# A change to a kernel

A Trainium2 kernel in Tile. Each change is traced through the code before it is run; then its result is given, and at the end why.

## The inputs

From the reference program:

~~~python
D_MODEL = 1024
BATCH = 1
SEQ = 2048
DEPTH = 1
CHUNK = 64
MEM_LEN = 256
FOX_HEADS = 8
FOX_HEAD_DIM = 64
FOX_WIDTH = FOX_HEADS * FOX_HEAD_DIM
POOL_WIDTH = D_MODEL - FOX_WIDTH
POOL_WINDOWS = (2, 4, 8, 16)
POOL_GROUPS = len(POOL_WINDOWS)
POOL_GROUP_DIM = POOL_WIDTH // POOL_GROUPS
IN_COLS = 3 * FOX_WIDTH + POOL_WIDTH + FOX_HEADS
MEM_HEADS = 4
MEM_HEAD_DIM = 128
MEM_WIDTH = MEM_HEADS * MEM_HEAD_DIM
D_FF = ((-(-8 * D_MODEL // 3) + 255) // 256) * 256
Q_BLOCK = 128
EPS = 1e-6
kernel_name = "fox_pool_hybrid_encoder"
_drawn_inputs = setup_inputs
def setup_inputs(seed: int = 0) -> dict:
    key = jax.random.key(seed)
    ks = jax.random.split(key, 24)
    f32 = jnp.float32
    D = D_MODEL
    def nrm(k, shape, fan_in):
        return jax.random.normal(k, shape, f32) * (fan_in ** -0.5)
    def gain(k, shape):
        return 1.0 + 0.05 * jax.random.normal(k, shape, f32)
    return {
        "x": jax.random.normal(ks[0], (BATCH, SEQ, D), f32),
        "mem": jax.random.normal(ks[1], (BATCH, MEM_LEN, D), f32),
        "g_mix": gain(ks[2], (DEPTH, D)),
        "w_in": nrm(ks[3], (DEPTH, D, IN_COLS), D),
        "b_forget": 3.0 + 0.5 * jax.random.normal(ks[4], (DEPTH, FOX_HEADS), f32),
        "g_q_fox": gain(ks[5], (DEPTH, FOX_HEAD_DIM)),
        "g_k_fox": gain(ks[6], (DEPTH, FOX_HEAD_DIM)),
        "w_pool": nrm(ks[7], (DEPTH, POOL_GROUPS, POOL_GROUP_DIM, POOL_GROUP_DIM), POOL_GROUP_DIM),
        "pool_scale": gain(ks[8], (DEPTH, POOL_WIDTH)),
        "w_out": nrm(ks[9], (DEPTH, D, D), D),
        "g_mem_q": gain(ks[10], (DEPTH, D)),
        "g_mem_kv": gain(ks[11], (DEPTH, D)),
        "w_mem_q": nrm(ks[12], (DEPTH, D, MEM_WIDTH), D),
        "w_mem_kv": nrm(ks[13], (DEPTH, D, 2 * MEM_WIDTH), D),
        "g_q_mem": gain(ks[14], (DEPTH, MEM_HEAD_DIM)),
        "g_k_mem": gain(ks[15], (DEPTH, MEM_HEAD_DIM)),
        "w_mem_out": nrm(ks[16], (DEPTH, MEM_WIDTH, D), MEM_WIDTH),
        "g_ffn": gain(ks[17], (DEPTH, D)),
        "w_gate_up": nrm(ks[18], (DEPTH, D, 2 * D_FF), D),
        "w_down": nrm(ks[19], (DEPTH, D_FF, D), D_FF),
    }
def setup_inputs(seed=0):
    import zlib
    import numpy as np
    out = dict(_drawn_inputs(seed))
    spreads = {}
    factors = {'g_q_fox': 6.075,
     'g_k_fox': 5.966,
     'g_mem_q': 8.0,
     'g_mem_kv': 8.0,
     'g_q_mem': 8.0,
     'g_k_mem': 8.0,
     'g_ffn': 8.0}
    for name, (base, spread) in spreads.items():
        noise = np.random.default_rng([zlib.crc32(name.encode()), seed]).standard_normal(out[name].shape)
        drawn = base * np.exp(spread * noise) if base else spread * noise
        out[name] = __import__('jax').numpy.asarray(drawn.astype(out[name].dtype))
    for name, factor in factors.items():
        out[name] = (out[name] * factor).astype(out[name].dtype)
    return out
~~~

## The kernel

This version passes the check below. Parts that the changes do not touch are left out, as marked.

~~~python
from contextlib import ExitStack
import concourse.bass as bass
import concourse.tile as tile
from concourse import mybir
from concourse.masks import make_identity
from concourse._compat import with_exitstack
F32 = mybir.dt.float32
F32R = mybir.dt.float32r
AF = mybir.ActivationFunctionType
ALU = mybir.AluOpType
AX = mybir.AxisListType
PSUM = bass.MemoryType.PSUM
DRAM = bass.MemoryType.DRAM
P = 128
S = 2048
D = 1024
KD = D // P
NT = S // P
H = 8
DH = 64
FOXW = H * DH
POOLW = D - FOXW
NG = 4
MEM = 256
MH = 4
MW = MH * P
# ... lines 27 to 30 left out
QKVF = 3 * FOXW + H
ZB = QKVF // 4
@with_exitstack
def block_kernel(ctx: ExitStack, tc: tile.TileContext, x, xT, memT, cols, rows, w_qkvf, w_p, w_pool, w_out,
                 w_mem_q, w_mem_kv, w_mem_out, w_gu, w_down, g_ffn_row, out):
# ... lines 36 to 38 left out
    act, dve, pool, pe, sp = nc.scalar, nc.vector, nc.gpsimd, nc.tensor, nc.sync
    def opened(stack, name, bufs=1, **kw):
        return stack.enter_context(tc.tile_pool(name=name, bufs=bufs, reuse_waits="tile", **kw))
    def f(ap):
        return ap.bitcast(F32)
    def sub_hi(lo, src, hi, eng=None):
        (eng or dve).tensor_tensor(out=lo, in0=src, in1=f(hi), op=ALU.subtract)
    def mm3(ps, st, mv, first, last, goes_on=False):
        (sh, sl), (mh, ml) = st, mv
# ... lines 48 to 50 left out
    def rsqrt(outp, ms, inv_n=None):
        if inv_n is not None:
            pool.tensor_scalar(out=ms, in0=ms, scalar1=inv_n, scalar2=EPS, op0=ALU.mult, op1=ALU.add)
        else:
            pool.tensor_scalar(out=ms, in0=ms, scalar1=EPS, scalar2=None, op0=ALU.add)
        n = ms.shape[-1]
        pool.tensor_tensor(out=outp, in0=ms, in1=mhalf[:, :n], op=ALU.pow)
    cst = opened(ctx, "cst")
    dr = opened(ctx, "dr", space=DRAM)
# ... lines 60 to 62 left out
    sp.dma_start(rowt[:], rows.partition_broadcast(P))
    g_mix, g_mem_q, g_mem_kv = (colt[:, 8 * i:8 * i + 8] for i in range(3))
    pscale, gq_mem, gk_mem = colt[:, 24:28], colt[:, 28:29], colt[:, 29:30]
    gqf, gkf, bfor = rowt[:, 0:64], rowt[:, 64:128], rowt[:, 128:136]
    pinv = rowt[:, 136:200].rearrange("p (g t) -> p g t", g=NG)
# ... lines 68 to 73 left out
    gffn = cst.tile([P, KD], F32, name="gffn")
    sp.dma_start(gffn[:], g_ffn_row.rearrange("(k p) -> p k", p=P))
    mhalf = cst.tile([P, 16], F32, name="mhalf")
    pool.memset(mhalf[:], -0.5)
    gqs = cst.tile([P, 2, DH], F32, name="gqs")
    dve.tensor_scalar(out=gqs[:, 0, :], in0=gqf, scalar1=-(DH ** -0.5), scalar2=None, op0=ALU.mult)
    dve.tensor_copy(gqs[:, 1, :], gkf)
    gqm = cst.tile([P, 1], F32, name="gqm")
# ... lines 82 to 88 stand in the diff
    mkvd = dr.tile([4, P, 1024], F32, name="mkvd")
    catT = [dr.tile([FOXW, 512], F32, name=f"catT{n}") for n in range(4)]
    poolT = [dr.tile([POOLW, 512], F32, name=f"poolT{n}") for n in range(4)]
    osum = {f"t{n}": dr.tile([P, 4, 512], F32, name=f"wo_t{n}") for n in range(1, 5)}
    h1d = [dr.tile([P, D], F32, name=f"h1d{n}") for n in range(NT)]
    h2d = [dr.tile([P, D], F32, name=f"h2d{n}") for n in range(NT)]
    xTk = xT.rearrange("(k p) t -> p k t", p=P)
    B = 256
    hps = ExitStack()
    hpa = opened(hps, "hpa")
    def slab(n, pl=None, dt=F32):
        n = ("qs", "kh", "kl", "cb")[n]
        return (pl or hpa).tile([P, S], dt, tag=n, name=n, bufs=1)
    pd = [dr.tile([P, NG, 512], F32, name=f"pd{n}") for n in range(4)]
    rstdd = [dr.tile([P, 4], F32, name=f"rstdd{n}") for n in range(4)]
    xstack, lstack = ExitStack(), ExitStack()
    zp = opened(lstack, "zp")
    jp = opened(lstack, "jp")
    xp = opened(xstack, "xp", side="right")
    class Slots:
        def __init__(self, pl, shape, name, n):
            self.pl, self.shape, self.name = pl, shape, name
            self.free = list(range(n))
        def take(self, dt):
            n = self.free.pop(0)
# ... lines 114 to 125 stand in the diff
        while len(xlow) > 4:
            xsl.free.append(xlow.pop(0))
        tiles = []
        for q in qs:
            n, raw = xsl.take(F32)
            sp.dma_start(raw[:], src[:, 2 * q:2 * q + 2, b * B:(b + 1) * B])
            tiles.append((n, raw))
        return tiles
    def x_split(tiles, part=None, qs=range(4)):
        for q in qs:
# ... lines 136 to 138 left out
            if part is not None:
                sq = part.v if q == 0 else zp.tile([P, 4, P], F32, tag="st", name="sq", bufs=4)[:].rearrange("p a c -> p (a c)")
# ... lines 141 to 143 left out
            m, lo = xsl.take(F32R)
            sub_hi(lo[:], raw[:], hi[:])
            xsl.free.append(n)
            xlow.append(m)
            tiles[q] = hi, lo
    def x_part(tiles, k):
        return tuple(t_[:, k % 2] for t_ in tiles[k // 2])
    def x_parts(tiles):
        return tuple(zip(*(x_part(tiles, k) for k in range(KD))))
    def split_gain(hi, lo, raw, gain):
        act.activation(hi, raw, AF.Copy, scale=gain)
        dve.scalar_tensor_tensor(out=lo, in0=raw, scalar=gain, in1=f(hi), op0=ALU.mult, op1=ALU.subtract)
    def split(hi, lo, raw, gain=None, eng=None):
        if gain is None:
            act.copy(hi, raw)
            sub_hi(lo, raw, hi, eng)
        else:
            split_gain(hi, lo, raw, gain)
    tt = lambda o, a_, b_, op, e_=dve: e_.tensor_tensor(out=o, in0=a_, in1=b_, op=op)
    cdr = cd[:].rearrange("(h i) t -> h (i t)", h=H)
    def load_values(h):
# ... lines 165 to 191 stand in the diff
        THIRDS = [slice(n * QKVF // 3, (n + 1) * QKVF // 3) for n in range(3)]
        def load_w_in(k):
            if k < KD - 1:
                w_raw[k] = wsl.take(F32)
                sp.dma_start(w_raw[k][1][:], w_qkvf[k * P:(k + 1) * P, :])
            else:
# ... lines 198 to 200 left out
        def split_w_in(k):
            whi[k] = wa.tile([P, QKVF], F32R, tag=f"wh{k}", name=f"wh{k}", bufs=1)
            wlo[k] = wsl.take(F32R)[1]
            if k < KD - 1:
                split(whi[k][:], wlo[k][:], w_raw[k][1][:], g_mix[:, k:k + 1])
                wsl.free.append(w_raw[k][0])
            else:
                for s, cs in zip(w_raw[k], THIRDS):
                    split(whi[k][:, cs], wlo[k][:, cs], s.t[:, :cs.stop - cs.start], g_mix[:, k:k + 1])
                    s.free()
# ... lines 211 to 213 left out
        def split_w_p(k):
            split(wph[k], wpl[k], wp_raw[k].v, g_mix[:, k:k + 1])
            wp_raw[k].free()
        def project_p(hs, ls, zs, ks, gs=range(NG)):
            per = NG // len(zs)
            for k, g in ([(k, g) for k in ks for g in range(NG)] if per == 1 else
                         [(k, g) for g in gs for k in ks]):
                mm3(zs[g // per][:, g % per], (wph[k][:, g * P:(g + 1) * P], wpl[k][:, g * P:(g + 1) * P]),
                    (hs[k], ls[k]), k == 0, k == KD - 1)
        msx2 = small([P, NT, 2], "msx2")
        msx = small([P, NT], "msx")
        rows_in = {}
        def load_rows(i):
            rows_in[i] = [Slot() for _ in range(2)]
            for a, s in enumerate(rows_in[i]):
                sp.dma_start(s.v, x[i * P:(i + 1) * P, a * TB:(a + 1) * TB])
        def square_rows(i):
            for a, s in enumerate(rows_in.pop(i)):
                act.activation(s.v, s.v, AF.Square, scale=1.0 / 32.0, accum_out=msx2[:, i, a:a + 1])
                s.free()
        def row_stats(T):
            qs_ = slice(4 * T, 4 * T + 4)
            tt(msx[:, qs_], msx2[:, qs_, 0], msx2[:, qs_, 1], ALU.add, pool)
            rsqrt(rstd[:, qs_], msx[:, qs_])
            sp.dma_start(rstdd[T][:], rstd[:, qs_])
        NB = S // B
        places = [slab(n, dt=F32R) for n in range(4)]
        for k in range(KD):
            wph[k], wpl[k] = (places[2 * c + k // 4][:, k % 4 * 512:(k % 4 + 1) * 512] for c in range(2))
        def keep_p(b, zs, i):
            st = stage("pst")
            st2 = st[:].rearrange("p a c -> p (a c)").rearrange("p (a c) -> p a c", a=2)
            if len(zs) == NG:
# ... lines 247 to 252 left out
        for q in range(4):
            xt += x_load(0, qs=(q,))
# ... lines 255 to 257 left out
        zs = [zpp.tile([P, 2, B], F32, tag="z", name="zp", bufs=4) for _ in range(NG)]
        for k in range(KD):
            if k % 2 == 0:
                x_split(xt, qs=(k // 2,))
# ... lines 262 to 265 left out
        stores = [keep_p(0, zs, i) for i in range(2)]
        xt = nxt_raw
        for b in range(1, NB):
            hs, ls = x_parts(xt)
            nxt_raw = x_load((b + 1) % NB)
            load_w_in(b)
# ... lines 272 to 286 stand in the diff
        row_stats(0)
        for s_ in stores:
            s_()
        def project(i, j, hs, ls, ns):
            zps = {n: zpp.tile([P, ZB], F32, tag="z", name="zps", bufs=4) for n in ns}
            ts = slice(j * P, (j + 1) * P)
            for n in ns:
                sl = slice(n * ZB, (n + 1) * ZB)
                for k in range(KD):
                    mm3(zps[n][:], (hs[k][:, ts], ls[k][:, ts]), (whi[k][:, sl], wlo[k][:, sl]), k == 0, k == KD - 1)
            return zps
        def scaled(i, zps):
            z = slab(i % 2)
            for n in zps:
                act.activation(z[:, n * ZB:(n + 1) * ZB], zps[n][:], AF.Copy, scale=rstd[:, i:i + 1])
            return z
        def normed_heads(i, z):
            vq = slab(3)
            vr = vq[:, :1024].bitcast(F32R).rearrange("p (h a d) -> p h a d", h=H, a=2)
            zv = z[:, 1024:1536].rearrange("p (h d) -> p h d", h=H)
            act.copy(vr[:, :, 0, :], zv)
            sub_hi(vr[:, :, 1, :], zv, vr[:, :, 0, :])
            sp.dma_start(vd[:, :, i, :].rearrange("h p c -> p h c"), vq[:, :1024].rearrange("p (h c) -> p h c", h=H))
            dve.tensor_tensor(out=fl[:, :, i], in0=z[:, 1536:1544], in1=bfor, op=ALU.add)
            qn = vq[:, 1024:]
            qf = qn.rearrange("p (h d) -> p h d", d=DH)
            act.activation(qn, z[:, :1024], AF.Square, scale=0.125)
            ms = small([P, 2 * H], "zms", 2)
            dve.tensor_reduce(out=ms[:], in_=qf, axis=AX.X, op=ALU.add)
            rq = small([P, 2 * H], "zrq", 2)
            rsqrt(rq[:], ms[:])
            return z, qn, rq
        def split_heads(z, qn, rq):
            qf = qn.rearrange("p (h d) -> p h d", d=DH)
            qa = qn.rearrange("p (a h d) -> p a h d", a=2, h=H)
            dve.tensor_tensor(out=qf, in0=z[:, :1024].rearrange("p (h d) -> p h d", d=DH),
# ... lines 323 to 329 stand in the diff
        def to_heads(i, zr, qs):
            for q in qs:
                st = stage("st")
                tp = tpp.tile([P, 4, P], F32, tag="tp", name="tp", bufs=3)
                for e in range(4):
# ... lines 335 to 341 stand in the diff
            sp.dma_start(raw.v.rearrange("p (g c) -> p g c", g=NG), w_pool.rearrange("g c d -> c g d"))
            wpool.extend(Slot(F32R) for _ in range(2))
            split(wpool[0].v, wpool[1].v, raw.v)
            raw.free()
        def window_load(g, T):
            if g == 0:
                rbs[T] = Slot()
                sp.dma_start(rbs[T].v, rstdd[T].rearrange("t q -> (t q)").partition_broadcast(P))
            s = Slot()
            sp.dma_start(s.t[:, HIS:], pd[T][:, g])
            return s
        quad = lambda v: v.rearrange("p (k c) -> p k c", k=4)
        def window(g, T, s):
            pT = s.t
            tt(quad(pT[:, HIS:]), quad(pT[:, HIS:]), rbs[T].v.rearrange("p (t q) -> p q t", q=4), ALU.mult)
            if g == NG - 1:
                rbs.pop(T).free()
            if T == 0:
                dve.memset(pT[:, :HIS], 0.0)
            else:
                dve.tensor_copy(pT[:, :HIS], tails[g][:])
            if T < NTB - 1:
                dve.tensor_copy(tails[g][:], pT[:, TB:])
            cur = s
            for st in range(g + 1):
                sh = 1 << st
                lead = 2 * sh - 1
                nx = Slot()
                tt(nx.t[:, lead:], cur.t[:, lead:], cur.t[:, lead - sh:HIS + TB - sh], ALU.add)
                if cur is not s:
                    cur.free()
                cur = nx
            if T == 0:
                fix = small([P, HIS], "fix")
                tt(fix[:], cur.t[:, HIS:2 * HIS], pinv[:, g], ALU.mult)
                tt(fix[:], fix[:], pT[:, HIS:2 * HIS], ALU.subtract)
            mixed = pT[:, HIS:]
            dve.scalar_tensor_tensor(out=mixed, in0=cur.t[:, HIS:], scalar=1.0 / (2 << g), in1=mixed,
                                     op0=ALU.mult, op1=ALU.subtract)
            if T == 0:
                dve.tensor_copy(pT[:, HIS:2 * HIS], fix[:])
            cur.free()
            mh, ml = Slot(F32R), Slot(F32R)
            split(mh.v, ml.v, mixed)
            s.free()
            return mh, ml
        def pooled(g, T, mx):
            ps = one_bank()
            gs = slice(g * P, (g + 1) * P)
            mm3(ps[:], (wpool[0].v[:, gs], wpool[1].v[:, gs]), tuple(m.v for m in mx), True, True)
            for m in mx:
                m.free()
            po = Slot()
            def rest():
                act.activation(po.v, ps[:], AF.Copy, scale=pscale[:, g:g + 1])
                pool.dma_start(poolT[T][g * P:(g + 1) * P, :], po.v)
                po.free()
            return rest
        def out_sums_load(n):
            k, cs = n // 2, slice(n % 2 * B, (n % 2 + 1) * B)
            r = [Slot() for _ in range(3)]
            for c in range(2):
                r0 = c * FOXW + k * P
                sp.dma_start(r[c].v.rearrange("p (a c) -> p a c", a=2),
                             w_out[r0:r0 + P, :].rearrange("p (a c) -> p a c", a=2)[:, :, cs])
            return r
        def out_sums(n, r):
            k, cs = n // 2, slice(n % 2 * B, (n % 2 + 1) * B)
            b11, b12 = r[0].v[:, :B], r[0].v[:, B:]
            b21, b22 = r[1].v[:, :B], r[1].v[:, B:]
            t3 = r[2].v[:, :B]
            tt(t3, b22, b12, ALU.subtract)
            tt(b12, b12, b11, ALU.subtract)
            tt(b22, b22, b12, ALU.subtract)
            tt(b21, b21, b22, ALU.subtract)
            for nm, v in (("t3", t3), ("t1", b12), ("t2", b22), ("t4", b21)):
                pool.dma_start(osum[nm][:, k, cs], v)
            for s in r:
                s.free()
        def cumulated():
            HN = H * NT
            sa, sb = Slot(), Slot()
            cp = [sa.t[:, n * HN:(n + 1) * HN] for n in range(4)] + [sb.t[:, :HN]]
            utri, e, mn = cp[:3]
            tots, car = (t_.rearrange("p (h i) -> p h i", h=H) for t_ in cp[3:])
            pool.affine_select(out=utri, in_=ones[:], pattern=[[1, P]], compare_op=ALU.is_ge, fill=0.0, base=0,
                               channel_multiplier=-1)
            pool.memset(cp[4], 0.0)
            yield
            flv = fl[:].rearrange("p h i -> p (h i)")
            dve.tensor_scalar(out=mn, in0=flv, scalar1=0.0, scalar2=None, op0=ALU.min)
            dve.scalar_tensor_tensor(out=e, in0=mn, scalar=2.0, in1=flv, op0=ALU.mult, op1=ALU.subtract)
            act.activation(e, e, AF.Exp)
            act.activation(e, e, AF.Ln, bias=ones[:, 0:1], scale=1.0)
            yield
            dve.tensor_tensor(out=e, in0=mn, in1=e, op=ALU.subtract)
            yield
            tot = one_bank()
            pe.matmul(tot[:, :HN], lhsT=ones[:], rhs=e, start=True, stop=True)
            dve.tensor_copy(cp[3], tot[:, :HN])
            for i in range(1, NT):
                pool.tensor_tensor(out=car[:, :, i:i + 1], in0=car[:, :, i - 1:i], in1=tots[:, :, i - 1:i], op=ALU.add)
            yield
            loc = one_bank()
            pe.matmul(loc[:, :HN], lhsT=utri, rhs=e, start=True, stop=True)
            dve.tensor_tensor(out=e, in0=loc[:, :HN], in1=cp[4], op=ALU.add)
            yield
            ctp = one_bank()
            pe.transpose(ctp[:, :P], e, ident[:])
            dve.tensor_copy(mn, ctp[:, :P])
# ... lines 452 to 476 stand in the diff
                if k == 0:
                    kvb[a, m] = zpp.tile([P, MW], F32, tag="z", name=f"kv{m}{a}", bufs=4)
# ... lines 479 to 489 stand in the diff
            for j in range(2):
# ... lines 491 to 543 stand in the diff
            for c in range(2):
                pe.matmul(ssp[:, m:m + 1], lhsT=mpart.v[:, c * B + m * P:c * B + (m + 1) * P], rhs=ones[:, 0:1], start=c == 0,
# ... lines 546 to 573 stand in the diff
        mks, msk = ([Slot() for _ in range(2)] for _ in range(2))
        heads_of = lambda v: v.rearrange("p (h d) -> p h d", h=MH)
        for m in range(2):
            act.activation(mks[m].v, kvb[0, m][:], AF.Copy, scale=mr[:, m:m + 1])
# ... lines 578 to 584 stand in the diff
        for m in range(2):
            ms = small([P, MH], "mkms", 2)
            dve.tensor_reduce(out=ms[:], in_=heads_of(msk[m].v), axis=AX.X, op=ALU.add)
            rk.append(small([P, MH], "mkr", 2))
            rsqrt(rk[m][:], ms[:], 1.0 / P)
        split_kv(12)
        kv(10)
        split_kv(13)
        kv(11)
        for m in range(2):
            tt(heads_of(mks[m].v), heads_of(mks[m].v), rk[m][:].unsqueeze(2).to_broadcast([P, MH, P]), ALU.mult)
        split_kv(14)
        kv(12)
        split_kv(15)
        kv(13)
        mkv = [kvp.tile([P, 1024], F32R, name=f"mkv{n}") for n in range(4)]
        mkh, mkl = (t_[:].rearrange("p (h m) -> p h m", h=MH) for t_ in mkv[:2])
        mvh, mvl = (t_[:].rearrange("p (m c) -> p m c", m=2) for t_ in mkv[2:])
        for m in range(2):
# ... lines 604 to 606 left out
            ms_ = slice(m * P, (m + 1) * P)
            split_gain(mkh[:, :, ms_], mkl[:, :, ms_], tp[:], gk_mem)
        for n in range(14, 16):
            kv(n)
        for n in range(2):
            pool.dma_start(mkvd[n], f(mkv[n][:]))
        for m in range(2):
# ... lines 614 to 627 stand in the diff
        sp.dma_start(raw, src[i // 4][:, i % 4 * P:(i % 4 + 1) * P].rearrange("(k p) t -> p k t", p=P))
    def load_first_pair():
        v = hp.tile([P, NT, P], F32R, tag="v", name="v", bufs=2)
        raw = [f(v[:, 4 * n:4 * n + 4]) for n in range(2)]
        lo = hp.tile([P, 4, P], F32R, tag="cm", name="x12l", bufs=3)
        hi = hp.tile([P, 4, P], F32R, tag="cm", name="x12h", bufs=3)
# ... lines 634 to 636 left out
        first_pair["x12"] = hi[:], lo[:]
        return raw
    def split_first_pair(raw):
        first_pair["raw"] = [r.rearrange("p k t -> p (k t)") for r in raw]
        for r, nm in zip(raw, ("x11", "x12")):
            hi, lo = first_pair[nm]
            act.copy(hi, r)
# ... lines 644 to 651 stand in the diff
        aps = opened(c0, "aps", space=PSUM)
        due = []
        def later(n, fn):
            due.append([n, fn])
        def tick():
            for e_ in due:
# ... lines 658 to 661 left out
        def score_items(unit):
            h, b = unit["u"]
            qs, kh, kl, cb, v = unit["head"]
            unit["l"] = l = tpool.tile([P, 4, 2], F32, tag="l", name="l", bufs=4)
            pool.memset(l[:], 0.0)
            unit["rows"] = []
            for q in range(4):
# ... lines 669 to 671 left out
                unit["rows"].append(s)
                cm = hp.tile([P, 512], F32, tag="cm", name="cm", bufs=3)
                w_ = (q + 1) * P
                pool.affine_select(out=cm[:, :w_], in_=cb[:, 512 * b:512 * b + w_], pattern=[[-1, w_]],
                                   compare_op=ALU.is_ge, fill=BIG, base=q * P, channel_multiplier=1)
                mx = tpool.tile([P, 5], F32, tag="mx", name="mx", bufs=8)
                for c in range(b + 1):
                    w = min(512, n - 512 * c)
                    wn = max(256, w)
                    cs = slice(512 * c, 512 * c + w)
                    ps = sps.tile([P, 512], F32, tag="s", name="sps", bufs=3)
                    for a, kk in enumerate((kh, kl)):
                        pe.matmul(ps[:, :wn], lhsT=qs[:, i * P:(i + 1) * P], rhs=kk[:, 512 * c:512 * c + wn],
                                  start=(a == 0), stop=(a == 1))
                    dve.tensor_tensor_reduce(out=s[:, cs], in0=ps[:, :w], in1=(cm[:, :w] if c == b else cb[:, cs]),
                                             scale=1.0, scalar=BIG, op0=ALU.add, op1=ALU.min, accum_out=mx[:, c:c + 1])
                    if c == b:
                        ng = mx[:, 4:5] if b else mx[:, 0:1]
                        if b:
                            later(3, lambda mx=mx, ng=ng: dve.tensor_reduce(out=ng, in_=mx[:, :b + 1], axis=AX.X,
                                                                             op=ALU.min))
                        def expo(s=s, l=l, q=q, ng=ng, n=n, g=0):
                            w2 = min(1024, n - 1024 * g)
                            sl = slice(1024 * g, 1024 * g + w2)
# ... lines 696 to 701 left out
        def inverse(unit):
            h, b = unit["u"]
            l = unit["l"]
            li = tpool.tile([P, 4], F32, tag="li", name="li", bufs=8)
# ... lines 706 to 709 left out
        def inverse_back(unit):
            h, b = unit["u"]
            unit["lb"] = lbs = tpool.tile([DH, 512], F32, tag="lbs", name="lbs", bufs=3)
            sp.dma_start(lbs[:], ld[4 * h + b].rearrange("t q -> (t q)").partition_broadcast(DH))
# ... lines 714 to 725 left out
        def value_items(unit):
# ... lines 727 to 732 left out
            def weighted(j, qa, ph, pl):
                for pm in (ph, pl):
# ... lines 735 to 743 left out
            for j in range(nk):
# ... lines 745 to 749 left out
                ph = tpool.tile([P, 512], F32R, tag="ph", name="ph", bufs=5)
                pl = tpool.tile([P, 512], F32R, tag="pl", name="pl", bufs=5)
                if qa < q0:
                    for t_ in (ph, pl):
                        pool.memset(f(t_[:, qa * P:q0 * P]), 0.0)
                sl = slice(q0 * P, 512)
                nchunk[0] += 1
                lag = LAG
                if nchunk[0] % SHARE == 0 and 0 < j < nk - 4:
                    lag += 2
                    pf = tpool.tile([P, 512], F32, tag="pf", name="pf", bufs=2)
                    act.copy(pf[:], tp[:])
                    pool.tensor_tensor(out=ph[:], in0=pf[:], in1=ones[:, 0:1].to_broadcast([P, 512]), op=ALU.mult)
                    sub_hi(pl[:], pf[:], ph[:], pool)
                else:
                    act.copy(ph[:, sl], tp[:, sl])
                    sub_hi(pl[:, sl], tp[:, sl], ph[:, sl])
                wait.append([lag, (j, qa, ph, pl)])
# ... lines 768 to 773 left out
        heads = {0: (*head0, v0)}
        units = [dict(u=(h, b)) for h in range(H) for b in range(NT // 4)]
        def halves(pl):
            t_ = [slab(n, pl, F32R) for n in range(4)]
            return [(t_[n // 4][:, n % 4 * 512:(n % 4 + 1) * 512], t_[2 + n // 4][:, n % 4 * 512:(n % 4 + 1) * 512])
                        for n in range(8)]
        def load_out_quarters():
            parts = halves(hpa)
            for n, (hi, lo) in enumerate(parts):
                ob[("b11", "b21")[n // 4], n % 4] = hi, lo
                def load(n=n, hi=hi, lo=lo):
                    raw = spool.tile([P, 512], F32, tag="s0", name="wor", bufs=4)
                    sp.dma_start(raw[:], w_out[n * P:(n + 1) * P, :512])
                    later(14, lambda: split(hi, lo, raw[:], eng=pool))
                later(4 + 4 * n, load)
        def load_out_sums():
            parts = halves(hpb)
            for c in range(4):
                nm = ("t2", "t1")[c // 2]
                raw = spool.tile([P, 1024], F32, tag="s1", name="wos", bufs=4)
                sp.dma_start(raw[:].rearrange("p (k c) -> p k c", k=2), osum[nm][:, 2 * (c % 2):2 * (c % 2) + 2])
                for n in range(2 * c, 2 * c + 2):
                    ob[nm, n % 4] = hi, lo = parts[n]
                    later(11 + 3 * n, lambda hi=hi, lo=lo, v=raw[:, n % 2 * 512:(n % 2 + 1) * 512]: split(hi, lo, v))
# ... lines 798 to 804 stand in the diff
                elif h + 1 == H and b == 3:
                    load_out_quarters()
                un["head"] = heads[h]
                yield from score_items(un)
            raw = load_first_pair()
            later(9, lambda: split_first_pair(raw))
# ... lines 811 to 814 left out
        with in_order(EN.DVE, EN.Activation, EN.SP):
            sg, vg = all_scores(), all_values()
            lead, more = 0, True
            while True:
                if more and lead < LEAD:
                    n = next(sg, None)
                    more = n is not None
                    lead += more
                else:
                    n = next(vg, None)
                    if n is None:
# ... lines 826 to 830 left out
    def turn(bank, src, n, hi, lo, gain=None):
        for q in range(0, n, 4):
# ... lines 833 to 835 left out
            if gain is None:
                act.copy(hi(q), tp[:])
                sub_hi(lo(q), tp[:], hi(q))
            else:
                act.activation(hi(q), tp[:], AF.Copy, scale=gain)
                dve.scalar_tensor_tensor(out=lo(q), in0=tp[:], scalar=gain, in1=f(hi(q)), op0=ALU.mult,
                                         op1=ALU.subtract)
    FT = 512
    hTd = [dr.tile([KD, P, FT], F32, name=f"hTd{n}") for n in range(S // FT)]
    actd = [[dr.tile([P, FT], F32, name=f"act{t}b{n}") for n in range(S // FT)] for t in range(NF)]
    SLABS = ("s2", "s1", "x11", "x12")
    NK = NF // 2
    wsum = [{f"t{n}": dr.tile([P, FT], F32, name=f"wt{n}k{k}") for n in range(1, 5)} for k in range(NK)]
    act_sum = [[{f"s{n}": dr.tile([P, FT], F32, name=f"as{n}k{k}p{p_}") for n in range(1, 5)} for k in range(NK)]
               for p_ in range(2)]
    late_d = {op: [dr.tile([P, FT], F32, name=f"{op}d{j}") for j in range(4)] for op in ("s3", "s4")}
    ops = {}
    def slab_op(op):
        n = SLABS.index(op)
        hi, lo = (slab(2 * (n % 2) + c, (hpa, hpb)[n // 2], F32R) for c in range(2))
        ops[op] = [(hi[:, j * FT:(j + 1) * FT], lo[:, j * FT:(j + 1) * FT]) for j in range(4)]
    def token_ops(ps_, j, raw, names, eng=dve):
# ... lines 858 to 861 left out
        def put(nm, v):
            if nm in names:
                split(*ops[nm][j], v)
            elif nm in late_d:
# ... lines 866 to 895 left out
        raw = pl.tile([P, KD, 2, P], F32, tag=tag, name="graw", bufs=2 if tag == "v" else 1)
# ... lines 897 to 944 left out
    def tile_place(i, pl):
        h1s[i] = (f(pair_place(7)[:]).rearrange("p a c -> p (a c)") if i % 6 == 2 else
                  pl.tile([P, D], F32, tag=f"h1{i % 6}", name="h1", bufs=1)[:])
# ... lines 948 to 958 left out
    def transposed(src, n, hi, lo, gain=None, bank=tp_bank):
# ... lines 960 to 1131 left out
    with mstack, ExitStack() as c0:
# ... lines 1133 to 1141 left out
        def weights_tm(pm, pTh, pTl, j):
            ts = slice(j * P, (j + 1) * P)
# ... lines 1144 to 1158 left out
        def mem_out(i, h1, mo, a):
            ts = slice((i % 2) * P, (i % 2 + 1) * P)
            as_ = slice(a * 512, (a + 1) * 512)
# ... lines 1162 to 1188 left out
        with in_order(EN.SP):
            pts, mod, wm = {}, {}, {}
# ... lines 1191 to 1193 left out
            for n in range(2, NT + 1):
# ... lines 1195 to 1215 left out
                if 0 <= i < NT:
                    if i % 2 == 0:
                        pts[i // 2] = [ptp.tile([P, MH, 2, B], F32R, tag=t, name=t, bufs=1) for t in ("pTh", "pTl")]
# ... lines 1219 to 1235 left out
                        wm[h, a] = hi, lo = [w4.tile([P, 512], F32R, name=f"wm{h}{a}{c}") for c in "hl"]
# ... lines 1237 to 1250 left out
            head = weight_ops(head_raw)
# ... lines 1252 to 1254 left out
    with hps, ExitStack() as c0:
# ... lines 1256 to 1316 left out
        def gate_up(ps_, between, follow, head, turned=0):
# ... lines 1318 to 1372 left out
        def down(ps_, between):
# ... lines 1374 to 1377 left out
            as_ = lambda nm: lambda k: act_sum[ps_][k][nm][:]
# ... lines 1379 to 1384 left out
            for n, (xs, wsrc, banks, begins, to) in enumerate(products):
# ... lines 1386 to 1399 left out
                def take(j, fresh):
                    o = outs[to][j]
                    dve.tensor_tensor(out=o, in0=ps[j], in1=o, op=ALU.add)
                    if not fresh or to == "21":
                        rows_, cs = place(j)
                        pool.dma_start(out[rows_, cs], o)
# ... lines 1406 to 1487 left out
def kernel(**inputs):
# ... lines 1489 to 1492 left out
    for name, a in _laid_out(inputs).items():
        arrays[f"in_{name}_dram"] = a
        args.append(nc.dram_tensor(f"in_{name}_dram", a.shape, mybir.dt.from_np(a.dtype), kind="ExternalInput").ap())
    args.append(nc.dram_tensor("out_0_dram", (S, D), F32, kind="ExternalOutput").ap())
# ... lines 1497 to 1500 left out
~~~

## The check

Each version is built for the chip and then run in the instruction-level simulator with its race detector on. The run must end, and the outputs must be finite and agree with the reference within bounds. A version can fail by a data race, a semaphore race, a deadlock, NaN or inf, wrong values, a read of memory that it has not written, or a refusal by the build. The simulator fills memory that was never written with NaN and refuses most reads of bytes that still belong to an earlier tile. Tile gives a tile its slot at its first write; tiles of one tag take their slots in the order in which the code first writes them, while other ready work may be reordered; a deadlock over slots is found when the kernel is built.

## Change 1, to the kernel above

~~~diff
--- before.py
+++ after.py
@@ -82,7 +82,7 @@
     dve.tensor_scalar(out=gqm[:], in0=gq_mem, scalar1=P ** -0.5, scalar2=None, op0=ALU.mult)
     rstd = cst.tile([P, NT], F32, name="rstd")
     fl = cst.tile([P, H, NT], F32, name="fl")
-    qkT = [dr.tile([4, P, S], F32, name=f"qkT{n}") for n in range(2 * H // 4)]
+    qkT = [[dr.tile([4, P, 512], F32, name=f"qkT{n}t{t}") for t in range(4)] for n in range(2 * H // 4)]
     vd = dr.tile([H, P, NT, P], F32, name="vd")
     cd = dr.tile([P, P], F32, name="cd")
     ld = [dr.tile([P, 4], F32, name=f"ld{n}") for n in range(4 * H)]
@@ -114,12 +114,14 @@
             return n, self.pl.tile(self.shape, dt, tag=f"{self.name}{n}", name=f"{self.name}{n}", bufs=1)
     HIS, TB, NTB = 16, 512, 4
     jsl = Slots(jp, [P, TB + HIS], "jl", 14)
+    jobs_in = [jsl]
     class Slot:
         def __init__(self, dt=F32):
-            self.n, self.t = jsl.take(dt)
+            self.of = jobs_in[0]
+            self.n, self.t = self.of.take(dt)
             self.v = self.t[:, :TB]
         def free(self):
-            jsl.free.append(self.n)
+            self.of.free.append(self.n)
     xsl = Slots(xp, [P, 2, B], "xl", 9)
     xlow = []
     def x_load(b, src=xTk, qs=range(4)):
@@ -165,27 +167,34 @@
         v = hp.tile([P, NT, P], F32R, tag="v", name="v", bufs=2)
         sp.dma_start(f(v[:]), vd[h])
         return v
-    def load_head(h, pl, queue=sp):
+    def load_head_part(h, head, n):
+        qs, kh, kl, cb = head
+        m, ts = h % 4, slice(512 * n, 512 * (n + 1))
+        sp.dma_start(f(qs[:, ts]), qkT[h // 4][n][m])
+        for a in range(2):
+            as_ = slice(a * DH, (a + 1) * DH)
+            sp.dma_start(f(kh[as_, ts]), qkT[2 + h // 4][n][m, :DH])
+            sp.dma_start(f(kl[as_, ts]), qkT[2 + h // 4][n][m, DH:])
+    def load_gates(h, cb):
+        sp.dma_start(cb[:], cdr[h].partition_broadcast(P))
+    def load_head(h, pl, parts=range(4)):
         qs, kh, kl = (slab(n, pl, F32R) for n in range(3))
         cb = slab(3, pl)
-        for lo, hi in ((0, 512), (512, 1536), (1536, S)) if h == 0 else ((0, S),):
-            ts = slice(lo, hi)
-            queue.dma_start(f(qs[:, ts]), qkT[h // 4][h % 4, :, ts])
-            for a in range(2):
-                as_ = slice(a * DH, (a + 1) * DH)
-                queue.dma_start(f(kh[as_, ts]), qkT[2 + h // 4][h % 4, :DH, ts])
-                queue.dma_start(f(kl[as_, ts]), qkT[2 + h // 4][h % 4, DH:, ts])
-            queue.dma_start(cb[:, ts], cdr[h, ts].partition_broadcast(P))
+        for n in parts:
+            load_head_part(h, (qs, kh, kl, cb), n)
+        if len(parts) == 4:
+            load_gates(h, cb)
         return qs, kh, kl, cb
-    head0 = []
+    head0, zs_home = [], hpa
     with xstack, in_order(EN.DVE, EN.Activation, EN.Pool, EN.SP):
         was = ExitStack()
         wa = opened(was, "wa", side="right")
         tpp = opened(xstack, "tpp", space=PSUM)
         zpp = opened(xstack, "zpp", space=PSUM)
-        small = lambda shape, tag, bufs=1: zp.tile(shape, F32, tag=tag, name=tag, bufs=bufs)
+        here = [zp]
+        small = lambda shape, tag, bufs=1: here[0].tile(shape, F32, tag=tag, name=tag, bufs=bufs)
         one_bank = lambda: tpp.tile([P, 512], F32, tag="ss", name="ss", bufs=1)
-        stage = lambda name: zp.tile([P, 4, P], F32, tag="st", name=name, bufs=4)
+        stage = lambda name: here[0].tile([P, 4, P], F32, tag="st", name=name, bufs=4 if here[0] is zp else 3)
         whi, wlo, w_raw = [None] * KD, [None] * KD, [None] * KD
         wph, wpl, wp_raw = [None] * KD, [None] * KD, [None] * KD
         wsl = Slots(wa, [P, QKVF], "wl", KD)
@@ -272,15 +281,13 @@
             for s_ in stores:
                 s_()
             zs = [zpp.tile([P, 2, B], F32, tag="z", name="zp", bufs=4) for _ in range(2)]
-            if b >= 2:
-                load_rows(b - 2)
+            load_rows(b - 1)
             project_p(hs, ls, zs, range(KD), (0, 1))
             split_w_in(b - 1)
             x_split(nxt_raw)
             stores = [keep_p(b, zs, 0)]
             project_p(hs, ls, zs, range(KD), (2, 3))
-            if b >= 2:
-                square_rows(b - 2)
+            square_rows(b - 1)
             stores.append(keep_p(b, zs, 1))
             xt = nxt_raw
         split_w_in(NB - 1)
@@ -323,7 +330,7 @@
                               in1=rq[:].unsqueeze(2).to_broadcast([P, 2 * H, DH]), op=ALU.mult)
             dve.tensor_tensor(out=qa, in0=qa, in1=gqs[:].unsqueeze(2).to_broadcast([P, 2, H, DH]),
                                op=ALU.mult)
-            zr = slab(2, dt=F32R)[:].rearrange("p (h a d) -> p h a d", h=2 * H, a=2)
+            zr = slab(2, zs_home, F32R)[:].rearrange("p (h a d) -> p h a d", h=2 * H, a=2)
             act.copy(zr[:, :, 0, :], qf)
             sub_hi(zr[:, :, 1, :], qf, zr[:, :, 0, :])
             return zr
@@ -335,7 +342,7 @@
                     pe.transpose(tp[:, e, :].bitcast(F32R),
                                  zr[:, 4 * q + e].rearrange("p a d -> p (a d)"), identr[:])
                 act.copy(st[:], tp[:])
-                sp.dma_start(qkT[q][:, :, i * P:(i + 1) * P].rearrange("h p t -> p h t"), st[:])
+                sp.dma_start(qkT[q][i // 4][:, :, i % 4 * P:(i % 4 + 1) * P].rearrange("h p t -> p h t"), st[:])
         wpool, rbs, tails = [], {}, [small([P, HIS], f"tail{g}") for g in range(NG)]
         def pool_weights():
             raw = Slot()
@@ -452,25 +459,24 @@
             sp.dma_start(cd[:], mn)
             yield
         kvraw, kvw, kvb = {}, {}, {}
-        EARLY = 3
+        EARLY = 8
         def load_kv(n):
             a, k = divmod(n, KD)
             s = Slot() if n < EARLY else None
-            kvraw[n] = v = s.v if s else kvp.tile([P, MW], F32, tag="kr", name="kr", bufs=8)[:]
-            kvraw[n, "s"] = s
-            sp.dma_start(v, w_mem_kv[k * P:(k + 1) * P, a * MW:(a + 1) * MW])
+            kvraw[n] = s, s.v if s else kvp.tile([P, MW], F32, tag="kr", name="kr", bufs=8)[:]
+            sp.dma_start(kvraw[n][1], w_mem_kv[k * P:(k + 1) * P, a * MW:(a + 1) * MW])
         def split_kv(n):
             k = n % KD
-            if n < EARLY:
+            s, raw = kvraw.pop(n)
+            if n < 2:
                 hl = [Slot(F32R) for _ in range(2)]
-                kvw[n] = tuple(s.v for s in hl)
-                kvraw[n, "hl"] = hl
+                kvw[n] = tuple(h_.v for h_ in hl)
             else:
                 t_ = kvp.tile([P, 2, MW], F32R, tag="kw", name="kw", bufs=8)
                 kvw[n] = t_[:, 0], t_[:, 1]
-            split(*kvw[n], kvraw[n], g_mem_kv[:, k:k + 1])
-            if n < EARLY:
-                kvraw[n, "s"].free()
+            split(*kvw[n], raw, g_mem_kv[:, k:k + 1])
+            if s:
+                s.free()
         def kv(n):
             a, k = divmod(n, KD)
             for m in range(2):
@@ -479,11 +485,11 @@
                 mh, ml = x_part(xt, k)
                 ms_ = slice(m * P, (m + 1) * P)
                 mm3(kvb[a, m][:], (mh[:, ms_], ml[:, ms_]), kvw[n], k == 0, k == KD - 1)
-            for s in kvraw.pop((n, "hl"), ()):
-                s.free()
         xt = nxt_raw
-        zr, st_, mx, po, jobs = None, None, None, None, {}
+        zr, st_, mxs, jobs = None, None, [], {}
         pool_weights()
+        sums_at = (0, 1, 2, 3, 4, 9, 10, 11)
+        averages = lambda i: [i] if i < 6 else [2 * i - 6, 2 * i - 5] if i < 8 else [i + 2] if i < 14 else []
         pts = {0: window_load(0, 0)}
         for b in range(NB):
             hs, ls = x_parts(xt)
@@ -491,53 +497,59 @@
                 i = 2 * b + j
                 if j == 0:
                     xt = x_load(b + 1) if b + 1 < NB else x_load(0, memT.rearrange("(k p) m -> p k m", p=P))
-                if i + 1 < NT:
-                    pts[i + 1] = window_load((i + 1) % NG, (i + 1) // NG)
-                if i < 10:
-                    load_rows(i + 6)
+                for w in averages(i + 1):
+                    pts[w] = window_load(w % NG, w // NG)
+                if i < 9:
+                    load_rows(i + 7)
                 if i >= 12:
-                    for n in {12: (0,), 13: (1,), 14: (2,)}.get(i, ()):
+                    for n in {14: range(3), 15: range(3, EARLY)}.get(i, ()):
                         load_kv(n)
-                elif i % 3 != 2:
-                    jobs["sums"] = out_sums_load(i - i // 3 - 0)
+                elif i in sums_at:
+                    jobs["sums"] = out_sums_load(sums_at.index(i))
                 zps = project(i, j, hs, ls, range(1))
                 if i > 1:
                     to_heads(i - 2, zr, (3,))
-                if mx is not None:
-                    po = pooled((i - 1) % NG, (i - 1) // NG, mx)
-                zps.update(project(i, j, hs, ls, range(1, 4)))
-                mx = window(i % NG, i // NG, pts.pop(i))
-                if po is not None:
+                pos = []
+                for n in range(1, 4):
+                    if mxs:
+                        for po in pos:
+                            po()
+                        w, m = mxs.pop(0)
+                        pos = [pooled(w % NG, w // NG, m)]
+                    zps.update(project(i, j, hs, ls, range(n, n + 1)))
+                mxs = [(w, window(w % NG, w // NG, pts.pop(w))) for w in averages(i)]
+                for po in pos:
                     po()
-                if i < 10:
-                    square_rows(i + 6)
-                if i >= 13:
-                    split_kv(i - 13)
+                if i < 9:
+                    square_rows(i + 7)
                 if i > 0:
                     zr = split_heads(*st_)
+                if i == NT - 1:
+                    split_kv(0)
+                    split_kv(1)
                 if "sums" in jobs:
-                    out_sums(i - i // 3, jobs.pop("sums"))
-                if i in (1, 5, 9):
-                    row_stats((i + 6) // 4)
+                    out_sums(sums_at.index(i), jobs.pop("sums"))
+                if i in (0, 4, 8):
+                    row_stats((i + 7) // 4)
                 if i == NT - 1:
                     was.close()
                     kvp = opened(xstack, "kvp", side="right")
-                    for n in range(EARLY, EARLY + 8):
-                        load_kv(n)
                 z = scaled(i, zps)
                 if i > 0:
-                    to_heads(i - 1, zr, range(3))
-                st_ = normed_heads(i, z)
+                    to_heads(i - 1, zr, range(3 if i < NT - 1 else 4))
+                if i < NT - 1:
+                    st_ = normed_heads(i, z)
                 if j == 0:
                     if b + 1 < NB:
                         x_split(xt)
                     else:
                         mpart = Slot()
                         x_split(xt, mpart)
-        cum = cumulated()
-        next(cum)
+        here[0] = kvp
+        jobs_in[0] = Slots(kvp, [P, TB + HIS], "kl", 6)
         kv(0)
-        to_heads(NT - 2, zr, (3,))
+        split_kv(2)
+        split_kv(3)
         kv(1)
         ssp = one_bank()
         for m in range(2):
@@ -546,28 +558,31 @@
                           stop=c == 1)
         mms, mr = small([P, 2], "mms"), small([P, 2], "mr")
         dve.tensor_copy(mms[:], ssp[:, :2])
+        rsqrt(mr[:], mms[:])
+        st_ = normed_heads(NT - 1, z)
+        for n in range(4, EARLY):
+            split_kv(n)
+        lstack.close()
+        hpb = opened(hps, "hpb")
+        hpa, hpb = hpb, hpa
+        for n in range(EARLY, 2 * KD):
+            load_kv(n)
+        head0.extend(load_head(0, hpa, range(3)))
+        cum = cumulated()
+        next(cum)
+        next(cum)
         kv(2)
-        po = pooled(NG - 1, NTB - 1, mx)
-        po()
-        rsqrt(mr[:], mms[:])
-        for n in range(3, 6):
-            split_kv(n)
+        kv(3)
+        split_kv(8)
         next(cum)
-        kv(3)
-        split_kv(6)
+        kv(4)
         zr = split_heads(*st_)
-        for n in range(EARLY + 8, 2 * KD):
-            load_kv(n)
-        kv(4)
         next(cum)
-        split_kv(7)
         kv(5)
-        next(cum)
-        split_kv(8)
+        split_kv(9)
         kv(6)
-        split_kv(9)
+        split_kv(10)
         kv(7)
-        split_kv(10)
         to_heads(NT - 1, zr, range(4))
         next(cum)
         kv(8)
@@ -578,7 +593,8 @@
         for m in range(2):
             act.activation(msk[m].v, mks[m].v, AF.Square)
         next(cum)
-        head0.extend(load_head(0, hpa))
+        load_gates(0, head0[3])
+        load_head_part(0, head0, 3)
         split_kv(11)
         kv(9)
         rk = []
@@ -614,14 +630,12 @@
             split_gain(mvh[:, m], mvl[:, m], kvb[1, m][:], mr[:, m:m + 1])
         for n in range(2, 4):
             pool.dma_start(mkvd[n], f(mkv[n][:]))
-        lstack.close()
         hp = opened(hps, "hp")
         v0 = load_values(0)
     LEAD, LAG = 22, 3
     EX, X2, INV = 7, 2, 2
     BACK, SCALE = 22, 12
     SHARE = 8
-    hpb = opened(hps, "hpb")
     ob, first_pair = {}, {}
     pair_tiles = lambda p_: (8 * (p_ // 4) + p_ % 4, 8 * (p_ // 4) + p_ % 4 + 4)
     def load_part(raw, src, i):
@@ -644,8 +658,8 @@
             sub_hi(lo, r, hi)
             first_pair[nm] = tuple(t_.rearrange("p k t -> p (k t)") for t_ in (hi, lo))
     with ExitStack() as c0:
+        tpool = opened(c0, "tpool")
         spool = opened(c0, "spool")
-        tpool = opened(c0, "tpool")
         tpool.tile([P, 96], F32, name="pad")
         sps = opened(c0, "sps", space=PSUM)
         tps = opened(c0, "tps", space=PSUM)
@@ -798,7 +812,7 @@
         def all_scores():
             for un in units:
                 h, b = un["u"]
-                if b == 1 and h + 1 < H:
+                if b == (1 if h else 2) and h + 1 < H:
                     heads[h + 1] = load_head(h + 1, (hpa, hpb)[(h + 1) % 2])
                 if b == 3 and h + 1 < H:
                     heads[h + 1] += (load_values(h + 1),)
~~~

### Trace

1. Hunks in order.
- `qkT` becomes 4×4 DRAM tiles [4,128,512].
- `Slot` takes from `jobs_in[0]` and frees to `self.of`.
- `load_head` splits into `load_head_part` and `load_gates`; `zs_home = hpa`.
- `small` and `stage` allocate from `here[0]`; tag `st` has 3 bufs in `kvp`.
- First loop: `load_rows(b - 1)`, `square_rows(b - 1)` for every b.
- `zr` is pinned to `zs_home`; `to_heads` stores to `qkT[q][i // 4]`.
- `EARLY` 3→8; raw slots for n<8, hi/lo slots for n<2, never freed.
- Second loop: new schedules for windows, rows, sums, stats; PSUM tag `ss` (1 buf).
- Tail: `lstack.close()` and `hpb` move earlier, `hpa`/`hpb` swap, a new 6-slot `kl` set in `kvp`, head 0 loads in pieces.
- `tpool` opens before `spool`; head 1 loads at b=2.

2. Row statistics. The first loop, b=1..7, squares tiles 0..6; `row_stats(0)` needs 0..3. The second loop, i=0..8, squares 7..15. `row_stats((i + 7) // 4)` at i=0,4,8 gives T=1,2,3, each after `square_rows` of 7, 11, 15 on the same trip. `scaled(i)` reads `rstd[:, i]`; column 4 is written at i=0 and read at i=4. All 16 columns are written first.

3. Windows. `averages`: i=0..5 → 0..5; i=6 → 6,7; i=7 → 8,9; i=8..13 → 10..15; none afterwards. That is 16 windows in order, so `tails[g]` of T−1 precedes T. Do the `rstdd` reads follow their writes? `window_load(4)` is traced at i=3 (T=1 written at i=0), w=8 at i=6 (T=2 at i=4), w=12 at i=9 (T=3 at i=8). Each follows. `rbs[2]` is taken at i=6 before `window(7)` frees `rbs[1]`; they are separate keys.

4. Pooling and bank `ss`. At i=7 `mxs` holds w=6,7. n=1 runs `pooled(6)`; n=2 runs `po()` for 6, then `pooled(7)`; n=3 finds `mxs` empty; the closing `for po in pos` drains 7. The reader of each `ss` tile is traced before the next `one_bank()`. Window 15 is built at i=13 and pooled at i=14, so the removed tail `pooled` is covered. `sums_at` has 8 entries below 12, giving n=0..7.

5. Can `jsl.free.pop(0)` run dry at 14 slots? At the start of i=6 the held slots are `wpool` 2, `mxs`(5) 2, `pts` 6,7 2, `rbs[1]` 1, total 7. Loading 8, 9 and `rbs[2]` gives 10, rows give 12. `pooled` frees 2 and takes 1: 11. `window(6)` (g=2) holds two `nx` at once: 13, ending at 12. `window(7)` frees `rbs[1]` (11), peaks at 13, ends at 12. `po()` and `square_rows` leave 9.
At i=7: `pts[10]` 10, rows 12, pooling 11, 10, then 9. `window(8)` peaks at 10 and `window(9)` at 12.
At i=9: start 6 (`wpool`, `mxs`, `pts[11]`, `rbs[2]`), loads 8, sums 11, pooling 10, `window(11)` frees `rbs[2]` and peaks at 11.
At i=11: start 6, load 7, sums 10, pooling 9, peak 11.
At i=14: start 4, kv raws 7, `mpart` 8 after pooling leaves 5+1 = 6; the corrected count is 6. At i=15: five raws give 11; `split_kv(0)` takes 2 (13), frees 1; `split_kv(1)` takes 2, reaching 14, frees 1. Exactly full, never over.

6. Does a reused slot wait on a reader traced later? A slot returns to the list only after its last reader is traced: `s.free()` follows `split`, `po.free()` follows the store. The `hl` slots for n=0,1 are read by `kv(0)` and `kv(1)`, both before `lstack.close()`. Raws 2..7 are split before it; `mpart` is read by the `ssp` matmuls before it.

7. What from `zp`/`jp` is read after the close? `st_ = normed_heads(NT - 1, z)` runs after `here[0] = kvp`, so `rq` lives in `kvp`; `z` and `qn` live in the old `hpa`. `mms` and `mr` are in `kvp`. `cumulated` takes `sa`, `sb` from `kl`, and `mks`, `msk` take 4: 6 of 6. `to_heads(15)` stages four tiles through 3 `st` bufs, each drained by its own store. The pool stores of `po` read `jp` bytes that `hpb` may reuse; those are ordinary accessors that the tile release depends on.

8. Slab tags under the swap. After `hpa, hpb = hpb, hpa`, head 0 loads into the new pool, leaving `z` (slab 1) and `vq` (slab 3) of tile 15 untouched in the old one. But `normed_heads` calls `slab(3)` with default `hpa`: it runs before the swap, so it lands in the old pool. `zr` uses `zs_home`, again the old pool. The previous `zr` (tile 14) is fully read at i=15 by `range(4)`, replacing the removed `to_heads(NT - 2, zr, (3,))`. For i=14, `(3,)` of tile 13 is issued at i=15 and of tile 12 at i=14. Head 1 takes `(hpa, hpb)[1]`, the old pool, whose last reader is `to_heads(15)`. Head 7 also sits there, leaving `hpa` for `load_out_quarters`.

9. `qkT` and `cd` reads. Parts 0..2 cover tiles 0..11, complete by i=13. Part 3 needs tile 15: `load_head_part(0, head0, 3)` follows `to_heads(NT - 1, zr, range(4))`. `cumulated` has six yields; the new tail has `next(cum)` twice, after `split_kv(8)`, after `split_heads`, after `to_heads`, and after the Square: six. The sixth issues `sp.dma_start(cd[:], mn)`, and `load_gates` comes right after. `fl[:, :, 15]` is written in `normed_heads` before the second `next`. Store index `i % 4 * P` in `qkT[q][i // 4]` matches load slice `512 * n`.

10. Tags `kr` and `kw`, 8 bufs each. `kr` holds n=8..15, exactly 8. `kw` serves n=2..15, so n=10 reuses the slot of n=2. `split_kv(10)` comes after `kv(6)`, and 11 after `kv(8)`, 15 (slot of 7) after `kv(12)`. Every `kv(n)` follows `split_kv(n)`: 2,3 early, 4..7 in the loop, 8 before `kv(4)`, 9 before `kv(6)`. PSUM tag `z`: the four `zps` of tile 15 are read by `scaled(15)` before `kv(0)` takes two.

11. SBUF in the tail. `kvp` holds `kr` 16 KiB, `kw` 32, `mkv` 16, `kl` 6×2112 B = 12.4, `st` 6, smalls: about 83 KiB. It replaces `wa` at 16×6176 B = 96.5 KiB. Two slab pools of 32 KiB, `xp` 34 KiB and `hp` with `v` 2×8 plus `cm` 6 bring the total near 206 KiB with constants, under about 208. `zp` and `jp` (about 38 KiB) overlap `kvp` only before `hpb` opens: lower still. In attention the set of pools is unchanged and only the order of two differs. `lstack` closes as the top of the left side, since `xp`, `wa` and `kvp` are on the right. Further attention tags are left out.

12. Weighing. No index, slot count or generator step fails. The riskiest new access is the early load of head 0 into bytes just released by `jp` and `zp`, closed by `for n in range(4, EARLY): split_kv(n)` standing before `lstack.close()`. Next come the 14-of-14 slot peak at i=15 and the `cd` read, closed by the sixth `next(cum)`. The version is expected to pass.

Verdict before the run: it passes the check (chance of passing: 80 in 100).

### Result

The version passed the check. It also gave the right result on a Trainium2 chip.

## Why change 1 passed

A near version deadlocked:

~~~text
DeadlockException: Deadlock detected!
Tile ss_2875 (needed by I-2876, InstMatmult from kernel.py::48) is waiting for a slot of tag 'ss' (without tag= or offset=, a tile's tag is its name) of pool 'tpp' (bufs=1); all of that tag's slots are held by ss_2870.
Tile jl13_2962 (needed by I-2964, InstTensorTensor from kernel.py::45) is waiting for a slot of tag 'jl13' (without tag= or offset=, a tile's tag is its name) of pool 'jp' (bufs=1); all of that tag's slots are held by jl13_2762.
If the tiles on a line above must be live at the same time, raise bufs= for their tag or give some of them another tag.
  line 1507, in kernel: with tile.TileContext(nc) as tc:
~~~

From that version to this one (the hunks that bear on the fault; 6 others are left out):

~~~diff
--- before.py
+++ after.py
@@ -512,11 +510,17 @@
                 if i > 1:
                     to_heads(i - 2, zr, (3,))
-                pos = [pooled(w % NG, w // NG, m) for w, m in mxs]
-                zps.update(project(i, j, hs, ls, range(1, 4)))
+                pos = []
+                for n in range(1, 4):
+                    if mxs:
+                        for po in pos:
+                            po()
+                        w, m = mxs.pop(0)
+                        pos = [pooled(w % NG, w // NG, m)]
+                    zps.update(project(i, j, hs, ls, range(n, n + 1)))
                 mxs = [(w, window(w % NG, w // NG, pts.pop(w))) for w in averages(i)]
                 for po in pos:
                     po()
-                if i < 10:
-                    square_rows(i + 6)
+                if i < 9:
+                    square_rows(i + 7)
                 if i > 0:
                     zr = split_heads(*st_)
~~~

The weak place is PSUM tag `ss` (`bufs=1`) at i=7 and i=8, where `mxs` holds two windows (6 and 7, then 8 and 9). The rule comes from the message and the code: a second `ss` tile gets the slot only after the first is read, so that read must not queue behind work that needs the second matmul.

The near version has `pos = [pooled(w % NG, w // NG, m) for w, m in mxs]` and runs both `po()` after the new `window` calls. `ss_2875` waits for `ss_2870`, whose reader is the `act.activation(po.v, ps[:], ...)` in `rest`. `pooled` has already freed `mh` and `ml`, so a new tile `jl13_2962`, written by `sub_hi`, waits for `jl13_2762`, likely an operand of the blocked matmul. Under `in_order(EN.DVE, EN.Activation, ...)` the next window's DVE work and its `act.copy` stand behind that wait, and `po()` behind them. The trip is likely i=7. Tile found the cycle while building, so no program existed.

The passing version runs `for po in pos: po()` before `pos = [pooled(w % NG, w // NG, m)]`. The last `po()` of a trip still follows `window`, but its matmul already had the bank, so the slots it reads are released.

The trace in hindsight. Step 4 decided it: `po()` for window 6 is traced before `pooled(7)`. Step 12 nevertheless ranked other accesses as riskiest.

Step 5 is false in "`window(8)` peaks at 10": from 9, `mh` and `ml` are taken before `s.free()`, so the peak is 11. The maximum of 14 at i=15 stands.

Step 11 is false in "only the order of two differs": besides `tpool` and `spool`, `hpb` now opens before `hp`.

Step 7 guessed that tile release orders the reuse of `jp` bytes, and step 11 summed space with tags left out. The pass settles both for the build and the simulator.

To carry over. When a loop trip starts to take two tiles of a `bufs=1` tag, check that the reader of the first is traced before the writer of the second. Under `in_order`, also check that this reader does not queue behind a tile reusing a slot that the second writer still reads.
